# A change to a kernel

A Trainium2 kernel in Tile. Each change is traced through the code before it is run; then its result is given, and at the end why.

## The inputs

From the reference program:

~~~python
D_MODEL = 1024
BATCH = 1
SEQ = 1024
DEPTH = 1
CTX_LEN = 256
GRID_W = 64
D_SSM = D_MODEL
SSM_HEADDIM = 64
SSM_HEADS = D_SSM // SSM_HEADDIM
SSM_GROUPS = 2
D_STATE = 128
D_CONV = 5
CHUNK = 128
D_POOL = D_MODEL
POOL_WINDOWS = (2, 4, 8, 16)
POOL_GROUP = D_POOL // len(POOL_WINDOWS)
D_MIX = D_SSM + D_POOL
D_XBC = D_SSM + 2 * SSM_GROUPS * D_STATE
D_IN_PROJ = D_SSM + D_XBC + 2 * SSM_HEADS + D_POOL
D_FF = 4 * D_MODEL
EPS = 1e-6
IN_SPLITS = (D_SSM, D_SSM + D_XBC, D_SSM + D_XBC + 2 * SSM_HEADS)
kernel_name = "hybrid_ssd_pool_dit_block"
_first_inputs = setup_inputs
_narrow_inputs = setup_inputs
~~~

The reference program's inputs, by name, type and shape:

~~~text
x: float32 [1, 1024, 1024]
c: float32 [1, 1024]
ctx: float32 [1, 256, 1024]
c_ctx: float32 [1024]
w_ada: float32 [1, 1024, 6144]
b_ada: float32 [1, 6144]
pre_mix_g: float32 [1, 1024]
post_mix_g: float32 [1, 1024]
pre_mlp_g: float32 [1, 1024]
post_mlp_g: float32 [1, 1024]
w_in: float32 [1, 1024, 3616]
conv_w: float32 [1, 5, 1536]
conv_b: float32 [1, 1536]
dt_bias: float32 [1, 2, 16]
a_log: float32 [1, 2, 16]
d_skip: float32 [1, 16]
ssm_norm_w: float32 [1, 1024]
pool_w: float32 [1, 4, 256, 256]
pool_scale: float32 [1, 1024]
w_out: float32 [1, 2048, 1024]
w_mlp1: float32 [1, 1024, 4096]
w_mlp2: float32 [1, 4096, 1024]
~~~

## The kernel

This version passes the check below. Parts that the changes do not touch are left out, as marked.

~~~python
from contextlib import ExitStack
import numpy as np
import concourse.bass as bass
import concourse.tile as tile
from concourse import mybir
F32 = mybir.dt.float32
F32R = mybir.dt.float32r
AF = mybir.ActivationFunctionType
ALU = mybir.AluOpType
PSUM = bass.MemoryType.PSUM
DRAM = bass.MemoryType.DRAM
P = 128
KT = 8
T = 1024
TB = 512
TC = 256
NB = T // TB
NCL = T // P
NCC = TC // P
H = 16
GW = 64
GR = T // GW
EPS = 1e-6
WINDOWS = (2, 4, 8, 16)
_VEC = {}
_NV = 0
# ... lines 27 to 32 left out
_MATS = ("ident", "U", "L", "SU", "SL", "ones", "c1024", "c512", "sel")
PX, PB, PC, PZ, PU = 0, 8, 10, 12, 20
def hybrid_block(ctx, tc, A):
    nc = tc.nc
    ve, ac, gp, pe, sy = nc.vector, nc.scalar, nc.gpsimd, nc.tensor, nc.sync
    class Pool:
        def __init__(self, stack, name, bufs, width=TB, nsq=4, **kw):
            kw.setdefault("reuse_waits", "tile")
            self.pool = stack.enter_context(tc.tile_pool(name=name, bufs=bufs, **kw))
            self.width, self.nsq = width, nsq
        def tile(self, *a, **kw):
            return self.pool.tile(*a, **kw)
    def new_pool(stack, name, bufs, **kw):
        return Pool(stack, name, bufs, **kw)
    const = ctx.enter_context(tc.tile_pool(name="const", bufs=1))
    dram = ctx.enter_context(tc.tile_pool(name="dram", bufs=1, space=DRAM))
    psd = ctx.enter_context(tc.tile_pool(name="psd", bufs=3, space=PSUM))
    psy = ctx.enter_context(tc.tile_pool(name="psy", bufs=1, space=PSUM))
    psm = ctx.enter_context(tc.tile_pool(name="psm", bufs=2, space=PSUM))
    poolA = ctx.enter_context(tc.tile_pool(name="poolA", bufs=4))
    wp = ctx.enter_context(tc.tile_pool(name="wp", bufs=2))
    def dense_ps(name):
        return psd.tile([P, TB], F32, tag="d", name=name)
    def pair_ps(name):
        return psm.tile([P, 2, TB], F32, tag="m", name=name)
    def misc_ps(name):
        return pair_ps(name)[:, 0]
    def stt(out, in0, s, in1, op0, op1):
        return ve.scalar_tensor_tensor(out=out, in0=in0, scalar=s, in1=in1, op0=op0, op1=op1)
    def stt_acc(out, a, b, total):
        return ve.scalar_tensor_tensor(out=out, in0=a, scalar=1.0, in1=b, op0=ALU.mult, op1=ALU.mult,
                                accum_out=total)
    def tt(out, a, b, op, eng=ve):
        eng.tensor_tensor(out=out, in0=a, in1=b, op=op)
    def act(out, in_, f, bias=0.0, scale=1.0):
        return ac.activation(out=out, in_=in_, func=f, bias=bias, scale=scale)
    def after(ins, prev):
        tc.add_manual_dep(
            ins.ins, prev.ins.name,
            mybir.DependencyInfo(mybir.DependencyClass.NoSync, mybir.DependencyReason.DATA),
            reason="order")
        return ins
    def ln_exp_tables():
        tc.keep_in_program_order(ac.preload_act_table_set("natural_log_exp_and_others"))
    vec = const.tile([P, _NV], F32, name="vec")
    sy.dma_start(vec, A["vec"])
    mats = const.tile([P, len(_MATS), P], F32, name="mats")
    sy.dma_start(mats, A["mats"])
    eps = const.tile([P, 1], F32, name="eps")
# ... lines 82 to 84 left out
    M = {n: mats[:, i, :] for i, n in enumerate(_MATS)}
    def V(name, i=0, n=None):
        a, b = _VEC[name]
        return vec[:, a + i : (b if n is None else a + i + n)]
    def load_raw(src, k=KT):
        raw = wp.tile([P, KT, P], F32, tag="raw", name="raw")
        sy.dma_start(raw[:, :k], src)
        return raw, k
    last_split = [None]
    def split_raw(raw, k=KT):
        hi = wp.tile([P, KT, P], F32R, tag="whi", name="whi")
        last_split[0] = act(hi[:, :k], raw[:, :k], AF.Copy)
        lo = wp.tile([P, KT, P], F32R, tag="wlo", name="wlo")
        tt(lo[:, :k], raw[:, :k], hi[:, :k].bitcast(F32), ALU.subtract)
        return hi, lo
    W = A["w_in"]
    order = [W[PB], W[PB + 1]] + [W[PX + m] for m in range(8)]
# ... lines 102 to 113 left out
    def fetch_raw(upto):
        while len(raws) < min(upto, len(order)):
            src = order[len(raws)]
            if isinstance(src, tuple):
                raws.append(load_raw(A["pool_w"][src[1]].rearrange("p m k c -> p (m k) c"), 4))
            else:
                raws.append(load_raw(src))
    def fetch(upto):
        while len(loaded) < min(upto, len(order)):
            fetch_raw(len(loaded) + 1)
            loaded.append(split_raw(*raws[len(loaded)]))
    def next_piece(ahead=1):
        i = used[0]
        used[0] += 1
        fetch(i + 1 + ahead)
        return loaded[i]
    last_mm = [None]
    def mm3(out, w, rhs, k0=0, kn=KT, rk0=0, start=True, stop=True, cols=None):
        whi, wlo = w
        rhi, rlo = rhs
        c = slice(None) if cols is None else cols
        for k in range(kn):
            a, b = whi[:, k0 + k, :], wlo[:, k0 + k, :]
            r, s = rhi[:, rk0 + k, c], rlo[:, rk0 + k, c]
            ins = pe.matmul(out, a, r, start=start and k == 0, stop=False)
            first = ins if k == 0 else first
            pe.matmul(out, a, s, start=False, stop=False)
            last_mm[0] = pe.matmul(out, b, r, start=False, stop=stop and k == kn - 1)
        return first
    def split(src, hi, lo):
        act(hi, src, AF.Copy)
        tt(lo, src, hi.bitcast(F32), ALU.subtract)
    class SumSq:
        def __init__(self, n, nk, name, pool):
            self.pair = pair_ps(name)
            self.ps = self.pair[:, 0]
            self.n, self.nk, self.k, self.q, self.pool = n, nk, 0, [], pool
        def tmp(self):
            return self.pool.tile([P, self.pool.width], F32, tag="sq", name="sq", bufs=self.pool.nsq)[:, : self.n]
        def add(self, src, later=False, sq=None):
            sq = self.tmp() if sq is None else sq
            ins = act(sq, src, AF.Square)
            self.q.append(sq)
            if len(self.q) == 4 and not later:
                self.round()
            return ins
        def round(self):
            mms = [pe.matmul(self.ps[32 * g : 32 * g + 32, : self.n], M["ones"][:, :32], self.q[g],
                             start=self.k == 0, stop=self.k + 4 == self.nk) for g in range(4)]
            self.q = []
            self.k += 4
            return mms[0]
        def rstd(self, comb, r=None):
# ... lines 167 to 172 left out
            if r is None:
                r = self.pool.tile([P, self.pool.width], F32, tag="rs_r", name="rs_r", bufs=1)[:, :n]
# ... lines 175 to 180 left out
    def modulated(src, r, G, sh, hi, lo, pool):
        n = src.shape[-1]
        t = pool.tile([P, pool.width], F32, tag="modt", name="modt", bufs=2)[:, :n]
        stt(t, src, G, r, ALU.mult, ALU.mult)
        act(hi, t, AF.Identity, bias=sh)
        return stt(lo, t, sh, hi.bitcast(F32), ALU.add, ALU.subtract)
    ada1 = const.tile([P, 16, 2], F32, name="ada1")
    G1 = const.tile([P, 8, 2], F32, name="G1")
    ada2 = const.tile([P, 32], F32, name="ada2")
    dtb = const.tile([P, 2, H], F32, name="dtb")
    aneg = const.tile([P, 2, H], F32, name="aneg")
    esR = ctx.enter_context(ExitStack())
    hctx = new_pool(esR, "hctx", 1, side="right")
    hc_hi = hctx.tile([P, KT, TC], F32R, name="hc_hi")
    hc_lo = hctx.tile([P, KT, TC], F32R, name="hc_lo")
# ... lines 196 to 198 left out
    cs = stW.tile([P, 8, 32], F32, name="cs")
# ... lines 200 to 202 left out
    xc = stW.tile([P, KT, TC], F32, name="xc")
    sy.dma_start(xc, A["ctxT"])
    wada = []
    for j in range(4):
        for hf in range(2):
            w = stW.tile([P, 4, TB], F32, tag="wada", name="wada", bufs=4)
# ... lines 209 to 216 left out
    def ada_mm(j):
        ps = dense_ps("adaps")
        for k in range(KT):
            g = k % 4
            last = pe.matmul(ps[32 * g : 32 * g + 32, :], cs[:, k, :], wada[2 * j + k // 4][:, k % 4, :],
                             start=k < 4, stop=k >= 4)
        ada_last.append(last)
        row = stW.tile([P, TB], F32, tag="row", name="row", bufs=2)
        act(row, ps, AF.Copy)
        return row
# ... lines 227 to 250 left out
    def ctx_early(j):
        for i in range(2):
            first = mm3(early[i][:, :TC], loaded[i], hc, k0=2 * j, kn=2, rk0=2 * j, start=j == 0, stop=j == 3)
            if i == 0 and j == 0:
                after(first, ada_last[3])
# ... lines 256 to 264 left out
    for b in range(NB):
        x_t = st0.tile([P, KT, TB], F32, name=f"xb{b}")
# ... lines 267 to 273 left out
    h_hi = [poolA.tile([P, KT, TB], F32R, tag="A", name=f"h_hi{b}") for b in range(NB)]
    h_lo = [poolA.tile([P, KT, TB], F32R, tag="A", name=f"h_lo{b}") for b in range(NB)]
    hb = [(h_hi[b], h_lo[b]) for b in range(NB)]
    last_exp, x_done = [None], [None]
    def x_norm():
        for b in range(NB):
# ... lines 280 to 288 left out
            for k in range(KT):
                x_done[0] = modulated(xb[b][:, k, :], r, G1[:, k, 0:1], ada1[:, k, 0:1], h_hi[b][:, k, :],
                          h_lo[b][:, k, :], st0)
                if k % 2:
                    yield
    def step(g, n=1):
        for _ in range(n):
            next(g, None)
# ... lines 297 to 306 left out
    w_l = ssd.tile([P, 2, NCL, H], F32, name="w_l")
    et_l = ssd.tile([P, NCL, 2, H], F32, name="et_l")
    LH = ssd.tile([P, KT, 2, P], F32R, name="LH")
    RH = [ssd.tile([P, TB], F32R, name=f"RH{i}") for i in range(2)]
    NSL = ssd.tile([P, P], F32R, name="NSL")
    NSU = ssd.tile([P, P], F32R, name="NSU")
    Ir = ssd.tile([P, P], F32R, name="Ir")
    w_c = ssd.tile([P, 2, NCC, H], F32, name="w_c")
    et_c = ssd.tile([P, 2, NCC, H], F32, name="et_c")
    s0_d = dram.tile([KT, P, 2, P], F32, name="s0_d")
    rows_d = dram.tile([H, 2, NCL, P], F32, name="rows_d")
    rh_d = dram.tile([H, 2, 2, NCL, P], F32, name="rh_d")
    lh_d = dram.tile([H, 2, NCL, 4, P], F32, name="lh_d")
    yg_d = dram.tile([KT, P, T], F32, name="yg_d")
    def dt_dense(hl, n, out):
        ps = dense_ps("dt_ps")
        for k in range(KT):
            g = k % 4
            o = ps[32 * g : 32 * g + 32, :n]
            pe.matmul(o, wdt[:, k, :], hl[0][:, k, :].bitcast(F32), start=k < 4, stop=False)
        for k in range(KT):
            g = k % 4
            o = ps[32 * g : 32 * g + 32, :n]
            pe.matmul(o, wdt[:, k, :], hl[1][:, k, :].bitcast(F32), start=False, stop=k >= 4)
        act(out, ps[:, :n], AF.Copy)
    def dt_chain(raws, nch, w_o, et_o, lat, pool):
        nn = nch * H
        sh = [P, 2, nch, H]
        def new(name):
            return pool.tile(sh, F32, name=name, tag=name)
        def fl(t):
            return t.rearrange("p a b c -> p (a b c)")
# ... lines 339 to 366 left out
        if lat:
# ... lines 368 to 373 left out
            rows = pool.tile([P, 2, P], F32, name="rows")
            ldt = pool.tile([P, 2, P], F32, name="ldt")
            act(rows, pa[:, 0, : 2 * P].rearrange("p (a b) -> p a b", a=2), AF.Copy)
            act(ldt, pa[:, 1, : 2 * P].rearrange("p (a b) -> p a b", a=2), AF.Copy)
            rsp = pool.tile([P, 2, 2, P], F32R, name="rsp")
            bsp = pool.tile([P, 2, 4, P], F32R, name="bsp")
# ... lines 380 to 406 left out
    def conv_taps(pad, n, i, out, center=None):
        w0, _ = _VEC["conv_w"]
        def wc(j):
            return vec[:, w0 + i * 5 + j : w0 + i * 5 + j + 1]
        if center is None:
            first = ve.tensor_scalar(out=out, in0=pad[:, 2 : 2 + n], scalar1=wc(2), scalar2=V("conv_b", i, 1),
                                     op0=ALU.mult, op1=ALU.add)
            after(first, x_done[0])
        for j in (0, 1, 3, 4):
            stt(out, pad[:, j : j + n], wc(j), out, ALU.mult, ALU.add)
    def conv_center(ps, i, out):
        w0, _ = _VEC["conv_w"]
        act(out, ps, AF.Identity, bias=V("conv_b", i, 1), scale=vec[:, w0 + i * 5 + 2 : w0 + i * 5 + 3])
# ... lines 420 to 423 left out
    wdt = cp.tile([P, KT, 32], F32, name="wdt")
    sy.dma_start(wdt, A["w_dt"])
    padc = cp.tile([P, 10, TC + 4], F32, name="padc")
    ve.memset(padc[:, :, 0:2], 0.0)
    ve.memset(padc[:, :, TC + 2 : TC + 4], 0.0)
    Bc = cp.tile([P, 2, NCC, P], F32, name="Bc")
# ... lines 430 to 438 left out
    dtr_c = cp.tile([P, TC], F32, name="dtr_c")
    dt_dense(hc, TC, dtr_c)
    for _ in xn:
# ... lines 442 to 444 left out
    Btok = ssb.tile([P, 2, NCL, P], F32, name="Btok")
    Cf = ssb.tile([P, 2, T], F32, name="Cf")
    CB = ssb.tile([P, 2, NCL, P], F32, name="CB")
    def ctx_work():
        ch = dt_chain(dtr_c, NCC, w_c, et_c, False, cp)
        fs = {}
        def feat(i):
            f = cp.tile([P, TC], F32, tag="cfeat", name="cfeat", bufs=10)
            conv_taps(padc[:, i], TC, (8, 9, 0, 1, 2, 3, 4, 5, 6, 7)[i], f)
            after(act(f, f, AF.Silu), last_exp[0])
            fs[i] = f
        def flip(i):
# ... lines 457 to 464 left out
            xt = cp.tile([P, TC], F32, tag="cxt", name="cxt", bufs=2)
            act(xt, pt[:, :TC], AF.Copy)
            xw = cp.tile([P, 2, NCC, P], F32, tag="cxw", name="cxw", bufs=3)
# ... lines 468 to 475 left out
        def states(i):
# ... lines 477 to 482 left out
            sf = cp.tile([P, 2, P], F32, tag="csf", name="csf", bufs=2)
# ... lines 484 to 505 left out
    def dense_blocks(w, evict, order_=(0, 1)):
        for b in order_:
            ps = dense_ps("dn")
            mm3(ps, w, hb[b])
            evict(b, ps)
    esL = ctx.enter_context(ExitStack())
    lp = new_pool(esL, "lp", 1)
    padl = [lp.tile([P, T + 4], F32, name=f"padl{i}") for i in range(2)]
# ... lines 514 to 516 left out
    Bf = lp.tile([P, 2, T], F32, name="Bf")
    dtr = lp.tile([P, T], F32, name="dtr_l")
    ind = lp.tile([P, TB], F32, name="ind")
# ... lines 520 to 525 left out
        after(act(t, M[n], AF.Copy, scale=sc), last_exp[0])
# ... lines 527 to 529 left out
    def lat_bc(i, w, blocks, pad):
        out = Bf[:, i] if i < 2 else Cf[:, i - 2]
        def ev(b, ps):
            act(pad[:, 2 + b * TB : 2 + (b + 1) * TB], ps, AF.Copy)
            conv_center(ps, 8 + i, out[:, b * TB : (b + 1) * TB])
        dense_blocks(w, ev, blocks)
    def lat_conv(i, pad):
        out = Bf[:, i] if i < 2 else Cf[:, i - 2]
        conv_taps(pad, T, 8 + i, out, True)
        act(out, out, AF.Silu)
# ... lines 540 to 556 left out
    for _ in lat_dt:
        pass
    for _ in cw:
# ... lines 560 to 581 left out
    pad = xp.tile([P, T + 4], F32, name="padx")
    ve.memset(pad[:, 0:2], 0.0)
    ve.memset(pad[:, T + 2 : T + 4], 0.0)
    def xs_tokens(m, f):
        xt = xp2.tile([P, NCL, P], F32, tag="xst", name="xst")
        xw = xp.tile([P, NCL, 2, P], F32, tag="xw", name="xw")
# ... lines 588 to 602 left out
    def xs_states(m, xw):
        g = m // 4
        S = xp.tile([P, NCL - 1, 2, P], F32, tag="S", name="S")
        S0 = xp2.tile([P, 2, P], F32, tag="S0", name="S0")
        sy.dma_start(S0, s0_d[m])
        for j0 in (0, 4):
            st = pair_ps("st").rearrange("p a (b q) -> p (a b) q", q=256)
# ... lines 610 to 625 left out
    def state_in(S, d, cc):
        j = cc - 1 if d == 0 else NCL - 2 - cc
        return S[0][:, d] if j < 0 else S[1][:, j, d]
    def load_rows(m, b):
        rh = RH[(2 * m + b) % 2]
        bs = slice(4 * b, 4 * b + 4)
        for l in range(2):
            gp.dma_start(rh[l : P : 32, :], rh_d[2 * m : 2 * m + 2, :, l, bs, :].rearrange("h d c t -> (h d) (c t)"))
        E = xp2.tile([P, 2, TB], F32, tag="E", name="E")
        for hh in range(2):
            sy.dma_start(
                E[hh * 64 : (hh + 1) * 64].rearrange("p d (c t) -> p d c t", t=P),
                rows_d[2 * m + hh : 2 * m + hh + 1, :, bs, :].broadcast_to([64, 2, 4, P]),
            )
        return rh, E
    def decays(m, b, rh, D):
        pa = [pair_ps("arg") for _ in range(2)]
        for d, mask in ((0, NSL), (1, NSU)):
            for hh in range(2):
                pe.matmul(pa[hh][:, d], mask, Ir.unsqueeze(1).broadcast_to([P, 4, P]), start=True, stop=False)
        for hh in range(2):
            for d in range(2):
                g = 32 * (2 * hh + d)
                pe.matmul(pa[hh][:, d], LH[g : g + 18, m, b], rh[g : g + 18, :], start=False, stop=True)
        for hh in range(2):
            act(D[:, hh], pa[hh], AF.Exp)
    def mats_y(m, b, D):
        g = m // 4
        tt(D[:, :, 0], D[:, :, 0], D[:, :, 1], ALU.add)
        for hh in range(2):
            tt(D[:, hh, 0], D[:, hh, 0],
               CB[:, g, 4 * b : 4 * b + 4].rearrange("p c t -> p (c t)"), ALU.mult)
    def off_out(m, b, S, E):
        g = m // 4
        po = pair_ps("off")
        for c in range(4):
            cc = b * 4 + c
            for d in range(2):
                pe.matmul(po[:, d, c * P : (c + 1) * P], state_in(S, d, cc), Cf[:, g, cc * P : (cc + 1) * P],
                          start=True, stop=True)
        tt(E, po, E, ALU.mult)
        tt(E[:, 0], E[:, 0], E[:, 1], ALU.add)
    def y_out(m, b, D, E, xt, xsf, zs):
        yp = psy.tile([P, TB], F32, tag="y", name="y")
# ... lines 670 to 680 left out
    crow = xp.tile([P, 1024], F32, name="crow")
    sy.dma_start(crow, A["c_row"].broadcast_to([P, 1024]))
    act(crow, crow, AF.Silu)
    c_d = dram.tile([1, 1024], F32, name="c_d")
    sy.dma_start(c_d, crow[0:1, :])
    def ada_rest(i, wt, crow):
        sy.dma_start(wt, A["w_ada2"][i])
        return stt_acc(wt, wt, crow, ada2[:, i : i + 1])
    pv = None
    for m in range(9):
# ... lines 691 to 695 left out
        if m < 8:
            w = next_piece()
            f = xp2.tile([P, T], F32, tag="xsf", name="xsf")
            def ev(b, ps):
                act(pad[:, 2 + b * TB : 2 + (b + 1) * TB], ps, AF.Copy)
                conv_center(ps, m, f[:, b * TB : (b + 1) * TB])
            dense_blocks(w, ev, (0,))
        if pv is not None:
            D = xp.tile([P, 2, 2, TB], F32, tag="D", name="D")
# ... lines 705 to 710 left out
        if pv is not None:
# ... lines 712 to 714 left out
            for i in range(2 * q, 2 * q + 2):
                ada_rest(i, xp.tile([P, 1024], F32, tag="wa2", name="wa2"), crow)
        if m < 8:
            act(f, f, AF.Silu)
        if pv is not None:
            D = xp.tile([P, 2, 2, TB], F32, tag="D", name="D")
# ... lines 721 to 723 left out
        if m < 8:
            w = next_piece()
            zs = xp2.tile([P, T], F32, tag="zs", name="zs")
# ... lines 727 to 734 left out
        if m < 8:
            S = xs_states(m, xw)
# ... lines 737 to 740 left out
    Gm = const.tile([P, 8], F32, name="Gm")
    G2 = const.tile([P, 8], F32, name="G2")
    Gf = const.tile([P, 8], F32, name="Gf")
# ... lines 744 to 748 left out
    def y_tile(i, name, dt=F32):
        return yq.tile([P, 4, TB], dt, tag=f"y{i}", name=name)
    BG = [(b, g) for b in range(NB) for g in range(2)]
    yn = {}
    d_d = dram.tile([KT, P, T], F32, name="d_d")
    o_d = dram.tile([NB, P, KT, TB], F32, name="o_d")
# ... lines 755 to 762 left out
    edge = up.tile([P, 4, GR + GW], F32, name="edge")
    WM = WINDOWS[-1]
    BOX = GR * GW
# ... lines 766 to 774 left out
        rs = []
# ... lines 776 to 796 left out
    def box_tile(name, l):
        return ux.tile([P, BOX], F32, tag=("ra", "rb")[l % 2], name=name)
    def box_input(gi, w):
# ... lines 800 to 802 left out
        cu_t = cup.tile([P, GR * (GW + WM - 1)], F32, tag="cu", name="cu")
# ... lines 804 to 807 left out
        def ev(b, ps):
            act(cu[:, b * 8 : (b + 1) * 8, h2 : h2 + GW], ps.rearrange("p (a b) -> p a b", b=GW), AF.Copy)
        dense_blocks(w, ev)
        return cu
    def box_diff(gi, m, cu):
# ... lines 813 to 816 left out
        ru_t = up.tile([P, (GR + WM - 1) * GW], F32, tag="ru", name="ru")
# ... lines 818 to 837 left out
        dv = up.tile([P, GR, GW], F32, tag="dv", name="dv")
        ncl = GW // nh
        for hf in range(nh):
            cs_ = slice(hf * ncl, (hf + 1) * ncl)
            src, n = ru[:, :, cs_], GR + wd - 1
            for l in range(lev):
                s_ = 1 << l
                n -= s_
                if l == lev - 1:
                    dst = dv[:, :, cs_]
                else:
                    dst = box_tile("br", l)[:, : n * ncl].rearrange("p (a b) -> p a b", b=ncl)
                tt(dst, src[:, 0:n, :], src[:, s_ : s_ + n, :], ALU.add)
                src = dst
        for a, b in ((0, h2), (GR - h2 + 1, GR)):
            if a < b:
# ... lines 854 to 856 left out
    def out_ssm(m):
        w = next_piece()
        for b in range(NB):
            ps = dense_ps("mixp")
            mm3(ps, w, yn[b, 0], kn=4, stop=False)
            mm3(ps, w, yn[b, 1], k0=4, kn=4, start=False)
            t = sg.tile([P, TB], F32, tag="sg", name="sg")
            act(t, ps, AF.Copy)
            sy.dma_start(o_d[b][:, m], t)
    def pool_mm(gi):
        w = next_piece()
        for b in range(NB):
            dr = dp.tile([P, 2, TB], F32, tag="dr", name="dr")
            sy.dma_start(dr, d_d[2 * gi : 2 * gi + 2, :, b * TB : (b + 1) * TB].rearrange("k p t -> p k t"))
            dh = dp.tile([P, 2, TB], F32R, tag="dh", name="dh")
            dl = dp.tile([P, 2, TB], F32R, tag="dl", name="dl")
            split(dr, dh, dl)
            ps = pair_ps("pw")
            for mm in range(2):
                m = gi * 2 + mm
# ... lines 877 to 880 left out
    yn_steps = y_norm()
    step(yn_steps)
    sy.dma_start(edge.rearrange("p a b -> p (a b)"), A["edge"].broadcast_to([P, 4 * (GR + GW)]))
    box = []
    pm = None
    nu = 0
    for kind, i in units:
        if kind == "u":
            gi = i // 2
            box.append((gi, i, box_input(gi, next_piece())))
            nu += 1
            if nu > 1:
                box_diff(*box.pop(0))
            if nu in (2, 3, 4):
                step(yn_steps, (0, 0, 5, 2, 3)[nu])
            if nu == 3:
                esY.close()
                ux = new_pool(esU, "ux", 1)
        elif kind == "o":
            out_ssm(i)
            if box and nu == 8:
                box_diff(*box.pop(0))
        else:
            if pm is None:
                esK.close()
                esU.close()
                pm = [(poolA.tile([P, KT, TB], F32R, tag="A", name=f"pm_hi{b}"),
                       poolA.tile([P, KT, TB], F32R, tag="A", name=f"pm_lo{b}")) for b in range(NB)]
                esD = ctx.enter_context(ExitStack())
                dp = new_pool(esD, "dp", 2, side="right")
                crow2 = dp.tile([P, 1024], F32, name="crow2", bufs=1)
                sy.dma_start(crow2, c_d.broadcast_to([P, 1024]))
            pool_mm(i)
            for j in range(16 + 2 * i, 18 + 2 * i):
                ada_rest(j, dp.tile([P, 1024], F32, tag="wa2", name="wa2"), crow2)
# ... lines 916 to 920 left out
    poolB = new_pool(ctx, "poolB", 2)
    t3 = new_pool(ctx, "t3", 1)
    zp = new_pool(ctx, "zp", 1)
    esX = ctx.enter_context(ExitStack())
    wx = new_pool(esX, "wx", 1, side="right")
    x1_d = dram.tile([NB, P, KT, TB], F32, name="x1_d")
    hid_d = [dram.tile([P, 8, 4, TB], F32, name=f"hid_d{c}") for c in range(4)]
    def z_tile(i, name, dt=F32):
        return zp.tile([P, KT, TB], dt, tag="Z" + i, name=name)
    def z_op(i):
        return zp.tile([P, 2, 4, TB], F32R, tag="Z" + i, name="hop")
    def a_op():
        return poolA.tile([P, 2, 4, TB], F32R, tag="A", name="hop")
    def split_op(op, src):
        act(op[:, 0], src, AF.Copy)
        tt(op[:, 1], src, op[:, 0].bitcast(F32), ALU.subtract)
    mix = [z_tile("ab"[b], f"mix{b}") for b in range(NB)]
    for b in range(NB):
        for h0 in (0, 2, 4, 6):
            sy.dma_start(mix[b][:, h0 : h0 + 2], o_d[b][:, h0 : h0 + 2])
    xr = []
    for b in range(NB):
        xr.append(poolB.tile([P, KT, TB], F32, tag="B", name="xr"))
# ... lines 944 to 946 left out
    def ada_load(j):
        sy.dma_start(gt[:, 1 + j % 3], A["w_ada2"][24 + j])
    def ada_sum(j):
        wt = gt[:, 1 + j % 3]
        stt_acc(wt, wt, gt[:, 0], ada2[:, 24 + j : 25 + j])
    mix_ssq = [None, None]
    def out_pool(m, blocks):
        w = next_piece()
        for b in blocks:
            ps = dense_ps("mixp")
            mm3(ps, w, pm[b])
            tt(mix[b][:, m], mix[b][:, m], ps, ALU.add)
    def mix_norm(b):
        ssq = mix_ssq[b]
        r = ssq.rstd("c1024")
        yield
        ssq = SumSq(TB, KT, "xms", t3)
        for half in range(2):
            for k in range(4 * half, 4 * half + 4):
# ... lines 966 to 973 left out
        for k in range(KT):
            stt(xr[b][:, k], mix[b][:, k], G2[:, k : k + 1], r, ALU.mult, ALU.mult)
            act(xr[b][:, k], xr[b][:, k], AF.Identity, bias=sh2[:, k : k + 1])
            if k % 4 == 3 and b == 0:
                hop[b, k // 4] = a_op()
                split_op(hop[b, k // 4], xr[b][:, k - 3 : k + 1])
                yield
        if b:
            hop[1, 0] = z_op("b")
            split_op(hop[1, 0], xr[b][:, 0:4])
            yield
            split_op(hop[1, 1], xr[b][:, 4:8])
    hop = {}
    def step_(g, n=1):
        for _ in range(n):
            if g is not None:
                next(g, None)
    for j in range(2):
        ada_load(j)
    for m in (0, 1):
        out_pool(m, (0, 1))
    mix_ssq[0] = SumSq(TB, KT, "mms", t3)
    for m in range(2, 8):
        out_pool(m, (0,))
        for k in (0, 1) if m == 2 else (m - 1,):
            mix_ssq[0].add(mix[0][:, k])
        ada_sum(m - 2)
        ada_load(m)
    n0 = mix_norm(0)
    mix_ssq[1] = SumSq(TB, KT, "mms", t3)
    for m in range(2, 8):
        out_pool(m, (1,))
        if m == 2:
            mix_ssq[0].add(mix[0][:, 7])
            ada_sum(6)
            ada_sum(7)
        step(n0, (0, 0, 1, 2, 1, 2, 0, 0)[m])
        if m == 6:
            for _ in n0:
# ... lines 1013 to 1020 left out
    ORDER = (1, 2, 6, 5, 7, 3, 4)
    BLK = {1: 0, 2: 1, 3: 2, 5: 3, 6: 4, 7: 5, 4: 6}
    def wload(src):
        if wraw:
            r1 = wp.tile([P, KT, P], F32, tag="raw", name="raw")
        else:
            r1 = wx.tile([P, KT, P], F32, tag="raw2", name="raw2", bufs=2)
        sy.dma_start(r1, src[0])
        r2 = wx.tile([P, KT, P], F32, tag="raw2", name="raw2", bufs=2)
        sy.dma_start(r2, src[1])
        return r1, r2
    def wsplit(i, src):
        if i < 3:
            o = wx.tile([P, 2, 4, P], F32R, tag="wx", name="wop", bufs=3)
        else:
            o = wp.tile([P, 2, 4, P], F32R, tag=("whi", "wlo")[(i - 3) % 2], name="wop")
        split_op(o, src)
        return o
    def wgen(raw, out):
        r1, r2 = raw
        a11, a12, a21, a22 = r1[:, 0:4], r1[:, 4:8], r2[:, 0:4], r2[:, 4:8]
        s2 = t3.tile([P, 4, P], F32, tag="s2", name="s2")
        tt(a21, a11, a21, ALU.subtract)
        tt(s2, a22, a21, ALU.subtract)
        out[1] = wsplit(0, a11)
        yield
        tt(a11, a11, s2, ALU.add)
        out[2] = wsplit(1, a12)
        yield
        tt(a12, a12, s2, ALU.subtract)
        out[6] = wsplit(2, s2)
        yield
        out[5] = wsplit(3, a11)
        yield
        out[7] = wsplit(4, a21)
        yield
        out[3] = wsplit(5, a12)
        yield
        out[4] = wsplit(6, a22)
        yield
    S1 = [(c, j) for c in range(4) for j in range(4)][3:]
    S2 = [(c, o) for c in range(4) for o in range(4)][:-2]
    srcs = [(A["w_mlp1"][8 * c + j], A["w_mlp1"][8 * c + 4 + j]) for c, j in S1]
    srcs += [(A["w_mlp2"][c, o], A["w_mlp2"][c, o + 4]) for c, o in S2]
    wraw, wops, at = [], [], [0]
    def wraw_upto(n):
        while len(wraw) < min(n, len(srcs)):
            wraw.append(wload(srcs[len(wraw)]))
    def next_gen():
        i = len(wops)
        if i == len(srcs):
            return None
        wraw_upto(i + 1)
        wops.append({})
        return wgen(wraw[i], wops[i])
    def mm_op(ps, w, h, start):
        for k in range(4):
            a, b_ = w[:, 0, k], w[:, 1, k]
            r, s = h[:, 0, k], h[:, 1, k]
            pe.matmul(ps, a, r, start=start and k == 0, stop=False, skip_group_check=not start)
            pe.matmul(ps, a, s, start=False, stop=False, skip_group_check=not start)
            pe.matmul(ps, b_, r, start=False, stop=k == 3, skip_group_check=not start)
    def s_pair(w, ops, evac, beside):
        x = dense_ps("sx")
        yw = pair_ps("syw")
        y, v = yw[:, 0], yw[:, 1]
        bank = {1: x, 6: x, 7: x, 4: x, 5: y, 3: y, 2: v}
        gen = next_gen()
        for p in ORDER:
            mm_op(bank[p], w[p], ops[p], p in (1, 5, 2))
            evac(p, bank[p])
            step_(gen)
            beside(p)
            if p == 1:
                wraw_upto(len(wops) + 1)
    def mm_plain(w, b):
        ps = dense_ps("m1")
        for kh in range(2):
            o = hop[b, kh]
            mm3(ps, w, (o[:, 0], o[:, 1]), k0=4 * kh, kn=4, start=kh == 0, stop=kh == 1)
        return ps
    def relu2(out, ps):
        act(out, ps, AF.Relu)
        act(out, out, AF.Square)
    hd = z_tile("a", "hid0")
    n1 = mix_norm(1)
    hop5 = a_op()
    hop[1, 1] = a_op()
    held = []
    for i in range(6):
        held.append((i, mm_plain(next_piece(), 0)))
        step(n1)
        if i:
            relu2(hd[:, held[0][0]], held[0][1])
            held.pop(0)
    for _ in n1:
        pass
    relu2(hd[:, 5], held[0][1])
    for p in range(3):
        gp.dma_start(hid_d[0][:, 0:2, p], hd[:, 2 * p : 2 * p + 2])
    h0, h1 = xr
    lo4, hi4 = slice(0, 4), slice(4, 8)
    wraw_upto(1)
    gen0 = next_gen()
    step_(gen0)
    def hm_sums():
        tt(h0[:, lo4], h1[:, lo4], h0[:, lo4], ALU.subtract)
        split_op(hop5, h0[:, lo4])
        yield
        tt(h1[:, lo4], h1[:, hi4], h1[:, lo4], ALU.subtract)
        yield
        tt(h1[:, hi4], h1[:, hi4], h0[:, lo4], ALU.subtract)
        yield
        tt(h0[:, hi4], h0[:, hi4], h1[:, hi4], ALU.subtract)
        yield
    hs = hm_sums()
    stg = z_tile("c", "stg")
    def t_sums(b11, b12, b21, b22, t):
        tt(t[:, 0], b12, b11, ALU.subtract)
        tt(t[:, 2], b22, b12, ALU.subtract)
        tt(t[:, 1], b22, t[:, 0], ALU.subtract)
        tt(t[:, 3], b21, t[:, 1], ALU.subtract)
    for p in range(3):
        for i in range(2):
            ps = mm_plain(next_piece(), 1)
            step_(hs)
            relu2(stg[:, (7, 0)[i]], ps)
        if p == 1:
            step_(gen0, 2)
        t_sums(hd[:, 2 * p], stg[:, 7], hd[:, 2 * p + 1], stg[:, 0], stg[:, 1:5])
        gp.dma_start(hid_d[0][:, 2:7, p], stg[:, 0:5])
    hops = {1: hop[0, 0], 2: hop[0, 1], 3: hop[1, 1], 5: hop5}
    hops[6] = z_op("b")
    split_op(hops[6], h1[:, hi4])
    step_(gen0, 4)
    wraw_upto(2)
    hops[7] = z_op("a")
    split_op(hops[7], h1[:, lo4])
    hops[4] = z_op("c")
    split_op(hops[4], h0[:, hi4])
    late = [None]
    def hidden(c, j):
        st = poolB.tile([P, KT, TB], F32, tag="B", name="stage")
        keep = {}
        def snap(ps):
            t = t3.tile([P, TB], F32, tag="sq", name="snap", bufs=4)
            act(t, ps, AF.Copy)
            return t
        def sq(k):
            act(st[:, k], st[:, k], AF.Relu)
            act(st[:, k], st[:, k], AF.Square)
        def evac(p, ps):
            if p in (1, 6, 5):
                keep[p] = snap(ps)
            elif p == 2:
                tt(st[:, 0], keep[1], ps, ALU.add)
                sq(0)
            elif p == 7:
                tt(st[:, 2], keep[5], ps, ALU.add)
                sq(2)
            elif p == 3:
                tt(st[:, 7], keep[6], ps, ALU.add)
                sq(7)
            else:
                relu2(st[:, 1], ps)
        def finish():
            t_sums(st[:, 0], st[:, 7], st[:, 1], st[:, 2], st[:, 3:7])
            n = 8 if c == 3 else 7
            gp.dma_start(hid_d[c][:, 0:n, j], st[:, 0:n])
        return evac, finish
    slots = {}
    def refill(c, p):
        o = a_op() if p in (1, 2, 5, 3) else z_op({6: "b", 7: "a", 4: "c"}[p])
        load_op(o, c, BLK[p])
        slots[p] = o
    def load_op(o, c, blk):
        for k in range(4):
            s = t3.tile([P, TB], F32, tag="sq", name="hraw", bufs=4)
            sy.dma_start(s, hid_d[c][:, blk, k])
            act(o[:, 0, k], s, AF.Copy)
            tt(o[:, 1, k], s, o[:, 0, k].bitcast(F32), ALU.subtract)
    done = None
    for i, (c, j) in enumerate(S1):
        evac, finish = hidden(c, j)
        prev_done = done
        last = i == len(S1) - 1
        def beside(p):
            if p == 1 and prev_done:
                prev_done()
            if last and p not in (3, 4):
                refill(0, p)
        s_pair(wops[i], hops, evac, beside)
        done = finish
    done()
    refill(0, 3)
    refill(0, 4)
    acc = [poolB.tile([P, KT, TB], F32, tag="B", name=f"acc{b}") for b in range(NB)]
    def add_up(t, ps, first):
        if first:
            act(t, ps, AF.Copy)
        else:
            tt(t, t, ps, ALU.add)
    for i, (c, o) in enumerate(S2):
        a11, a12, a21, a22 = (acc[b][:, m] for m in (o, o + 4) for b in range(NB))
        def evac(p, ps):
            t = {1: a11, 2: a11, 6: a12, 3: a12, 7: a22, 5: a22, 4: a21}[p]
            add_up(t, ps, c == 0 and p in (1, 6, 5, 4))
        ops = dict(slots)
        def beside(p):
            if o == 3:
                refill(c + 1, p)
        s_pair(wops[len(S1) + i], ops, evac, beside)
    esX.close()
    fin = new_pool(ctx, "fin", 1, side="right")
    x1 = [fin.tile([P, KT, TB], F32, tag="x1", name="x1"), None]
    sy.dma_start(x1[0], x1_d[0])
    b12 = z_op("c")
    fops = {(0, 0): slots[1], (0, 1): slots[2], (1, 0): b12, (1, 1): slots[3]}
    wq = [zp.tile([P, 2, 2, KT, P], F32R, tag="Z" + i, name="wq") for i in "ba"]
    MO = (0, 4, 1, 5, 2, 6, 3, 7)
    def final(b, cols):
        n = cols.stop - cols.start
        ssq = SumSq(n, KT, "fms", t3)
        def finished(m):
            ssq.add(acc[b][:, m, cols])
            act(acc[b][:, m, cols], acc[b][:, m, cols], AF.Copy, scale=Gf[:, m : m + 1])
        for i, m in enumerate(MO[4:]):
            w = wq[i // 2][:, i % 2]
            if b == 0:
                raw, _ = load_raw(A["w_mlp2"][3, m])
                act(w[:, 0], raw, AF.Copy)
                tt(w[:, 1], raw, w[:, 0].bitcast(F32), ALU.subtract)
            ps = dense_ps("m2")[:, :n]
            for kh in range(2):
                op = fops[b, kh]
                mm3(ps, (w[:, 0], w[:, 1]), (op[:, 0], op[:, 1]), k0=4 * kh, kn=4, start=kh == 0,
                    stop=kh == 1, cols=cols)
            if i < 2:
                finished(MO[2 * i])
                finished(MO[2 * i + 1])
            tt(acc[b][:, m, cols], acc[b][:, m, cols], ps, ALU.add)
            yield
            if i == 1:
                finished(MO[4])
                finished(MO[5])
            if i > 1:
                finished(m)
        r = ssq.rstd("c1024")
        for h0 in range(0, KT, 2):
            ks = slice(h0, h0 + 2)
            a = acc[b][:, ks, cols]
            tt(a, a, r.unsqueeze(1).broadcast_to([P, 2, n]), ALU.mult)
            tt(a, a, x1[b][:, ks, cols], ALU.add)
            sy.dma_start(A["out"][b][:, ks, cols], a)
            yield
    parts = [final(0, slice(0, TB)), final(1, slice(0, 256)), final(1, slice(256, 512))]
    step(parts[0], 2)
    load_op(b12, 3, 7)
    step(parts[0], 2)
    x1[1] = poolA.tile([P, KT, TB], F32, tag="A", name="x1")
    sy.dma_start(x1[1], x1_d[1])
    for prev_p, p in zip(parts, parts[1:]):
        for m in range(4):
            step(p)
            step(prev_p)
    for _ in parts[2]:
        pass
def _pieces(w):
    k, n = w.shape
    return np.ascontiguousarray(w.reshape(k // P, P, n // P, P).transpose(2, 1, 0, 3))
def _cols(v):
    return np.ascontiguousarray(v.reshape(-1, P).T)
# ... lines 1293 to 1342 left out
def kernel(**inputs):
# ... lines 1344 to 1347 left out
    aps = {
        k: nc.dram_tensor("in_" + k, v.shape, mybir.dt.from_np(v.dtype), kind="ExternalInput").ap()
        for k, v in a.items()
    }
    aps["out"] = nc.dram_tensor("out_0", (NB, P, KT, TB), F32, kind="ExternalOutput").ap()
# ... lines 1353 to 1358 left out
~~~

## The check

Each version is built for the chip and then run in the instruction-level simulator with its race detector on. The run must end, and the outputs must be finite and agree with the reference within bounds. A version can fail by a data race, a semaphore race, a deadlock, NaN or inf, wrong values, a read of memory that it has not written, or a refusal by the build. The simulator fills memory that was never written with NaN and refuses most reads of bytes that still belong to an earlier tile. Tile gives a tile its slot at its first write; tiles of one tag take their slots in the order in which the code first writes them, while other ready work may be reordered; a deadlock over slots is found when the kernel is built. The race detector takes semaphore waits and drains, with what follows from them, as order. Queue order serves between TensorE's matmuls and transposes, except in the row-tile case below; on another engine it does not order a compute instruction's write after an earlier compute instruction's read, whatever the distance. It also counts as data races, when nothing orders them, two engines on one PSUM bank and 32-partition quadrant, reads included; two matmuls from different row tiles of one tiling mode into one bank and quadrant; and two Pool instructions in which different Q7 cores both read or both write the same 16 partitions, the cores being counted from each operand's start partition. A wait on an engine's compute instruction covers its earlier compute instructions. Most reads of SBUF or PSUM bytes last written under another tensor's name are refused, padding included.

## Change 1, to the kernel above

~~~diff
--- before.py
+++ after.py
@@ -1029,50 +1029,61 @@
         r2 = wx.tile([P, KT, P], F32, tag="raw2", name="raw2", bufs=2)
         sy.dma_start(r2, src[1])
         return r1, r2
-    def wsplit(i, src):
+    nsplit = [0]
+    def wsplit(src):
+        i = nsplit[0] % 7
+        nsplit[0] += 1
         if i < 3:
             o = wx.tile([P, 2, 4, P], F32R, tag="wx", name="wop", bufs=3)
         else:
             o = wp.tile([P, 2, 4, P], F32R, tag=("whi", "wlo")[(i - 3) % 2], name="wop")
         split_op(o, src)
         return o
-    def wgen(raw, out):
-        r1, r2 = raw
+    def wgen(i):
+        r1, r2 = wraw[i]
+        out = wops[i]
         a11, a12, a21, a22 = r1[:, 0:4], r1[:, 4:8], r2[:, 0:4], r2[:, 4:8]
-        s2 = t3.tile([P, 4, P], F32, tag="s2", name="s2")
+        out[1] = wsplit(a11)
         tt(a21, a11, a21, ALU.subtract)
+        s2 = t3.tile([P, 4, P], F32, tag=("s2", "rs_r")[i % 2], name="s2")
         tt(s2, a22, a21, ALU.subtract)
-        out[1] = wsplit(0, a11)
         yield
         tt(a11, a11, s2, ALU.add)
-        out[2] = wsplit(1, a12)
+        out[2] = wsplit(a12)
         yield
         tt(a12, a12, s2, ALU.subtract)
-        out[6] = wsplit(2, s2)
-        yield
-        out[5] = wsplit(3, a11)
-        yield
-        out[7] = wsplit(4, a21)
-        yield
-        out[3] = wsplit(5, a12)
-        yield
-        out[4] = wsplit(6, a22)
+        out[6] = wsplit(s2)
+        yield
+        out[5] = wsplit(a11)
+        yield
+        out[7] = wsplit(a21)
+        yield
+        out[3] = wsplit(a12)
+        yield
+        out[4] = wsplit(a22)
         yield
     S1 = [(c, j) for c in range(4) for j in range(4)][3:]
     S2 = [(c, o) for c in range(4) for o in range(4)][:-2]
     srcs = [(A["w_mlp1"][8 * c + j], A["w_mlp1"][8 * c + 4 + j]) for c, j in S1]
     srcs += [(A["w_mlp2"][c, o], A["w_mlp2"][c, o + 4]) for c, o in S2]
-    wraw, wops, at = [], [], [0]
+    groups = [(0, 1)] + [(i,) for i in range(2, 11)] + [(i, i + 1) for i in range(11, len(srcs), 2)]
+    seq = [(i, p) for gr in groups for p in ORDER for i in gr]
+    wraw, wops, wg, at = [], {}, {}, [0]
     def wraw_upto(n):
         while len(wraw) < min(n, len(srcs)):
             wraw.append(wload(srcs[len(wraw)]))
-    def next_gen():
-        i = len(wops)
-        if i == len(srcs):
-            return None
-        wraw_upto(i + 1)
-        wops.append({})
-        return wgen(wraw[i], wops[i])
+    def next_op():
+        if at[0] == len(seq):
+            return
+        i, p = seq[at[0]]
+        at[0] += 1
+        if p == 1:
+            wraw_upto(i + 1)
+            wops[i] = {}
+            wg[i] = wgen(i)
+        next(wg[i], None)
+        if p == 4:
+            wraw_upto(i + 3)
     def mm_op(ps, w, h, start):
         for k in range(4):
             a, b_ = w[:, 0, k], w[:, 1, k]
@@ -1080,19 +1091,19 @@
             pe.matmul(ps, a, r, start=start and k == 0, stop=False, skip_group_check=not start)
             pe.matmul(ps, a, s, start=False, stop=False, skip_group_check=not start)
             pe.matmul(ps, b_, r, start=False, stop=k == 3, skip_group_check=not start)
-    def s_pair(w, ops, evac, beside):
-        x = dense_ps("sx")
-        yw = pair_ps("syw")
-        y, v = yw[:, 0], yw[:, 1]
-        bank = {1: x, 6: x, 7: x, 4: x, 5: y, 3: y, 2: v}
-        gen = next_gen()
+    def s_group(gr, ops, evacs, beside):
+        bank = {}
+        for i in gr:
+            x = dense_ps("sx")
+            yw = pair_ps("syw")
+            y, v = yw[:, 0], yw[:, 1]
+            bank[i] = {1: x, 6: x, 7: x, 4: x, 5: y, 3: y, 2: v}
         for p in ORDER:
-            mm_op(bank[p], w[p], ops[p], p in (1, 5, 2))
-            evac(p, bank[p])
-            step_(gen)
-            beside(p)
-            if p == 1:
-                wraw_upto(len(wops) + 1)
+            for i, evac in zip(gr, evacs):
+                mm_op(bank[i][p], wops[i].pop(p), ops[p], p in (1, 5, 2))
+                evac(p, bank[i][p])
+                next_op()
+                beside(p, i == gr[-1])
     def mm_plain(w, b):
         ps = dense_ps("m1")
         for kh in range(2):
@@ -1121,8 +1132,7 @@
     h0, h1 = xr
     lo4, hi4 = slice(0, 4), slice(4, 8)
     wraw_upto(1)
-    gen0 = next_gen()
-    step_(gen0)
+    next_op()
     def hm_sums():
         tt(h0[:, lo4], h1[:, lo4], h0[:, lo4], ALU.subtract)
         split_op(hop5, h0[:, lo4])
@@ -1146,24 +1156,30 @@
             step_(hs)
             relu2(stg[:, (7, 0)[i]], ps)
         if p == 1:
-            step_(gen0, 2)
+            wraw_upto(2)
+            for _ in range(2):
+                next_op()
         t_sums(hd[:, 2 * p], stg[:, 7], hd[:, 2 * p + 1], stg[:, 0], stg[:, 1:5])
         gp.dma_start(hid_d[0][:, 2:7, p], stg[:, 0:5])
     hops = {1: hop[0, 0], 2: hop[0, 1], 3: hop[1, 1], 5: hop5}
     hops[6] = z_op("b")
     split_op(hops[6], h1[:, hi4])
-    step_(gen0, 4)
-    wraw_upto(2)
+    next_op()
+    next_op()
+    hops[4] = z_op("c")
+    split_op(hops[4], h0[:, hi4])
     hops[7] = z_op("a")
     split_op(hops[7], h1[:, lo4])
-    hops[4] = z_op("c")
-    split_op(hops[4], h0[:, hi4])
-    late = [None]
-    def hidden(c, j):
+    next_op()
+    next_op()
+    def hidden(c, j, apart):
         st = poolB.tile([P, KT, TB], F32, tag="B", name="stage")
         keep = {}
-        def snap(ps):
-            t = t3.tile([P, TB], F32, tag="sq", name="snap", bufs=4)
+        def snap(p, ps):
+            if p == 1 and apart:
+                t = t3.tile([P, TB], F32, tag="sq", name="snap", bufs=4)
+            else:
+                t = st[:, {1: 0, 6: 7, 5: 2}[p]]
             act(t, ps, AF.Copy)
             return t
         def sq(k):
@@ -1171,7 +1187,7 @@
             act(st[:, k], st[:, k], AF.Square)
         def evac(p, ps):
             if p in (1, 6, 5):
-                keep[p] = snap(ps)
+                keep[p] = snap(p, ps)
             elif p == 2:
                 tt(st[:, 0], keep[1], ps, ALU.add)
                 sq(0)
@@ -1188,48 +1204,75 @@
             n = 8 if c == 3 else 7
             gp.dma_start(hid_d[c][:, 0:n, j], st[:, 0:n])
         return evac, finish
-    slots = {}
-    def refill(c, p):
-        o = a_op() if p in (1, 2, 5, 3) else z_op({6: "b", 7: "a", 4: "c"}[p])
-        load_op(o, c, BLK[p])
-        slots[p] = o
-    def load_op(o, c, blk):
+    slots, queue = {}, []
+    def op_pieces(o, c, blk):
         for k in range(4):
             s = t3.tile([P, TB], F32, tag="sq", name="hraw", bufs=4)
             sy.dma_start(s, hid_d[c][:, blk, k])
+            queue.append((o, k, s))
+    def convert(n):
+        for o, k, s in queue[:n]:
             act(o[:, 0, k], s, AF.Copy)
             tt(o[:, 1, k], s, o[:, 0, k].bitcast(F32), ALU.subtract)
-    done = None
-    for i, (c, j) in enumerate(S1):
-        evac, finish = hidden(c, j)
-        prev_done = done
-        last = i == len(S1) - 1
-        def beside(p):
-            if p == 1 and prev_done:
-                prev_done()
-            if last and p not in (3, 4):
-                refill(0, p)
-        s_pair(wops[i], hops, evac, beside)
-        done = finish
-    done()
-    refill(0, 3)
-    refill(0, 4)
+        del queue[:n]
+    class Refill:
+        def __init__(self):
+            self.ready, self.n, self.todo = [], 0, 0
+        def start(self, c):
+            self.c, self.todo = c, 7
+        def __call__(self, p, freed):
+            if queue:
+                convert(2 if self.n % 2 == 0 else 1)
+                self.n += 1
+            if self.todo and freed:
+                self.ready.append(p)
+                self.todo -= 1
+            if self.ready and not queue:
+                p = self.ready.pop(0)
+                o = a_op() if p in (1, 2, 5, 3) else z_op({6: "b", 7: "a", 4: "c"}[p])
+                op_pieces(o, self.c, BLK[p])
+                slots[p] = o
+    refill = Refill()
+    done = []
+    for gr in groups:
+        if gr[0] >= len(S1):
+            break
+        hid = [hidden(*S1[i], i == 0 or len(gr) == 2 and i == gr[1]) for i in gr]
+        first, ends = list(done), [h[1] for h in hid]
+        done = ends
+        if gr[-1] == len(S1) - 1:
+            refill.start(0)
+        def beside(p, last):
+            if first:
+                first.pop(0)()
+            if p == 4 and len(ends) == 2:
+                ends.pop(0)()
+            refill(p, last)
+        s_group(gr, hops, [h[0] for h in hid], beside)
+    for d in done:
+        d()
     acc = [poolB.tile([P, KT, TB], F32, tag="B", name=f"acc{b}") for b in range(NB)]
     def add_up(t, ps, first):
         if first:
             act(t, ps, AF.Copy)
         else:
             tt(t, t, ps, ALU.add)
-    for i, (c, o) in enumerate(S2):
+    def adder(c, o):
         a11, a12, a21, a22 = (acc[b][:, m] for m in (o, o + 4) for b in range(NB))
         def evac(p, ps):
             t = {1: a11, 2: a11, 6: a12, 3: a12, 7: a22, 5: a22, 4: a21}[p]
             add_up(t, ps, c == 0 and p in (1, 6, 5, 4))
-        ops = dict(slots)
-        def beside(p):
-            if o == 3:
-                refill(c + 1, p)
-        s_pair(wops[len(S1) + i], ops, evac, beside)
+        return evac
+    class Slots:
+        def __getitem__(self, p):
+            return slots[p]
+    for gr in groups:
+        if gr[0] < len(S1):
+            continue
+        c, o = S2[gr[0] - len(S1)]
+        if o == 2:
+            refill.start(c + 1)
+        s_group(gr, Slots(), [adder(*S2[i - len(S1)]) for i in gr], refill)
     esX.close()
     fin = new_pool(ctx, "fin", 1, side="right")
     x1 = [fin.tile([P, KT, TB], F32, tag="x1", name="x1"), None]
@@ -1274,8 +1317,11 @@
             sy.dma_start(A["out"][b][:, ks, cols], a)
             yield
     parts = [final(0, slice(0, TB)), final(1, slice(0, 256)), final(1, slice(256, 512))]
-    step(parts[0], 2)
-    load_op(b12, 3, 7)
+    op_pieces(b12, 3, 7)
+    step(parts[0], 1)
+    convert(2)
+    step(parts[0], 1)
+    convert(2)
     step(parts[0], 2)
     x1[1] = poolA.tile([P, KT, TB], F32, tag="A", name="x1")
     sy.dma_start(x1[1], x1_d[1])
~~~

### Trace

1. Hunks in order.
- `wsplit` picks its tag from `nsplit % 7` (wx ×3, then whi, wlo, whi, wlo). `wgen(i)` splits a11 first; s2 alternates tags "s2" and "rs_r".
- `groups`, `seq` and `next_op` replace `next_gen`; raw loads after p==4 go up to `i + 3`.
- `s_group` takes one psd tile and one psm pair per member and interleaves members per p.
- Prologue: 1+2+2+2 `next_op` calls; `wraw_upto(2)` earlier; hops[4] split before hops[7].
- `snap` writes into `st` planes unless p==1 and `apart`.
- `op_pieces`, `convert`, `Refill` stagger the operand reloads (tags sq, A, Za/Zb/Zc).
- The S1 and S2 loops run over groups; S2 reads `slots` live.
- The tail loads b12 in pieces.

2. Counts. len(S1)=13, len(S2)=14, srcs=27. Groups: (0,1), singles 2..10, pairs (11,12), (13,14) … (25,26). S1 ends at (11,12), so S2 is seven pairs. seq has 189 entries, and production runs 7 ahead of consumption in the same order. Entry n+7 reuses the slot class of entry n and is written after matmul n is traced. wx has 3 slots for classes 0..2; whi and wlo have 2 each. The ring closes. Prologue: classes 3 and 4 (whi, wlo) are written after the last `mm_plain`, so the `next_piece` users are finished.

3. s2 algebra. Old: a21=a11−a21, s2=a22−a21, split a11. New: split a11 first, then the same two ops. a11 is unmodified until after the first yield, so the values agree. Tag rs_r holds [P,TB] fp32 = 2048 B; s2 is 4·128·4 = 2048 B. In a pair one index is even and one odd, so the two s2 tiles use different tags. wgen(1) writes rs_r after `for _ in n1` has finished with r; `final` takes rs_r after all wgens. No cycle there. Whether `rstd`'s `bufs=1` matches the pool default: t3 has bufs 1, so it does.

4. Raw slots. raw2 has bufs=2; tag raw in wp has 2. wraw[0] is (raw2, raw2), since `wraw` is empty on the first call. wraw[1] is (raw, raw2). So wraw[1]'s r2 is a third raw2 tile and needs a slot held by wraw[0]. Does wraw[0] release one before wraw[1] is needed? seq starts (0,1),(1,1),(0,2),(1,2),(0,6),(1,6),(0,5),(1,5),(0,7),(1,7),(0,3),(1,3),(0,4),(1,4).

5. Release of wraw[0]. r1 (a11, a12) is last read by `out[3] = wsplit(a12)`, entry 10, (0,3). r2 is last read by `wsplit(a22)`, entry 12. So the first raw2 slot frees after entry 10. Entry 1, (1,1), contains `out[1] = wsplit(a11)`, which reads r1 (tag raw), and `tt(a21, a11, a21)` plus s2, which read r2 and wait for that slot. Tile may reorder ready work, so the question is whether entry 10 depends on wraw[1]'s r2.

6. Dependencies of entry 10. Its class is 10%7=3, tag whi, slots 2. whi tiles in order: entries 3, 5, 10, 12. Tiles of one tag are first written in code order, so entry 10 follows entry 3 and entry 5, and needs a slot freed by one of them.
- Entry 5 is (1,6): `out[6] = wsplit(s2)` of wgen(1), class 5, (5−3)%2=0, tag whi. Its first write `act(op[:, 0], src)` reads s2 of wgen(1).
- That s2 is `tt(s2, a22, a21)`, reading r2 of wraw[1].
- r2 of wraw[1] waits for a raw2 slot, released after entry 10 (or 12, also whi).

The chain: entry 10's first write comes after entry 5's first write (tag order), entry 5 needs s2(1), s2(1) needs the r2(1) DMA, and that DMA needs entry 10 or entry 12 done. Entry 12, class 5, whi, is also behind entry 5. This is a cycle.

7. Is there a line that breaks it? `wload` is printed in full: `if wraw: r1 = wp.tile(... "raw")` else raw2, then `r2 = wx.tile(..., tag="raw2", bufs=2)`. `wraw` is defined empty at `wraw, wops, wg, at = [], {}, {}, [0]`, and the first `wraw_upto(1)` evaluates `wload` before `append`, so both tiles of wraw[0] are raw2. The diff does not touch `wload`. In the passing code wgen(0) ran all seven steps (1+2+4) before `wraw_upto(2)`, so both slots were releasable. Even without the tag order, entry 10 needs a whi slot: entry 3 is (1,2), splitting a12 of r1(1), freed by matmul (1,2), which is possible; so the slot alone would not bind, but the first-write order for the tag does. Entry 10 is also traced after matmul 3 only, yet the tile order still places it behind entry 5. The pool wx is built with `reuse_waits="tile"`, and it creates no third slot.

8. Space. A third raw2 slot is not requested; wx keeps 2×4 KiB raw2 and 3×4 KiB wx. No growth of note anywhere; s2 on rs_r shares an existing slot.

9. PSUM per pair. Two psd tiles of 3 and two psm pairs of 2. Each member has its own x, y, v banks; `start` on p in (1,5,2) falls on distinct banks. A following group's pair waits on evacuation of p=3, which is traced earlier. Closed.

10. Snap into `st`. keep[1]=st[:,0], keep[6]=st[:,7], keep[5]=st[:,2], each added in place to the same plane, same values as before. poolB has 2 slots: group (0,1) waits on xr releases, which come after the hops splits in the prologue. At (11,12) member 11 writes st at p=1 while st(10) is live; finish(10) runs at the first `beside`; member 12 is `apart` and first writes st at p=2. Closed.

11. Later raw loads. For pair (11,12): `wraw_upto(i + 3)` at p==4 loads two sets with raw ×2 and raw2 ×2, which fit once earlier sets finish. Only the first pair carries three raw2 tiles.

12. Refill, briefly. A reload takes three calls (2,1,1 pieces with n running parity; 2+1+2 on others). In pair (11,12), 14 calls: p=1 ready at call 2, loaded; next loads about every 3 calls, so about 1, 2, 6, 5, part of 7 are issued before S2. In S2 the remaining ones continue, two calls per p: p=7 is read at the 9th matmul, 3 at the 11th, 4 at the 13th, after their conversions. `Refill` during S1 reads hid_d[0], written long before. For c=3 it reads blocks j=3 from finish(12), traced earlier. The last pair (25,26) is S2[12]=(3,0), o=0, so no restart; slots 1, 2, 3 are ready for `fops`. No fault is established here.

13. Weighing. The raw2/whi cycle of steps 5–7 sits in printed lines, holds on every schedule, and arises at build time, before any simulated access. A slot deadlock found by the build is the forecast.

Verdict before the run: it deadlocks (chance of passing: 6 in 100).

### Result

The version deadlocked.

~~~text
DeadlockException: Deadlock detected!
Tile raw2_6482 (needed by I-6483, InstDMACopy from kernel.py::1030) is waiting for a slot of tag 'raw2' (without tag= or offset=, a tile's tag is its name) of pool 'wx' (bufs=2); all of that tag's slots are held by raw2_6326, raw2_6328.
Tile raw_6716 (needed by I-6717, InstDMACopy from kernel.py::1028) is waiting for a slot of tag 'raw' (without tag= or offset=, a tile's tag is its name) of pool 'wp' (bufs=2); all of that tag's slots are held by raw_6480, raw_6696.
If the tiles on a line above must be live at the same time, raise bufs= for their tag or give some of them another tag.
  line 1399, in kernel: with tile.TileContext(nc) as tc, ExitStack() as ctx:
~~~

## Trying a fix

Steps 4 to 7 found this: raw2_6326 and raw2_6328 are both tiles of wraw[0], and raw2_6482 is wraw[1]'s r2, loaded at line 1030. Tag raw's raw_6716, behind raw_6480 and raw_6696, is a later set's r1, stalled by the same cycle.

~~~diff
--- before.py
+++ after.py
@@ -1027,5 +1027,8 @@
             r1 = wx.tile([P, KT, P], F32, tag="raw2", name="raw2", bufs=2)
         sy.dma_start(r1, src[0])
-        r2 = wx.tile([P, KT, P], F32, tag="raw2", name="raw2", bufs=2)
+        if len(wraw) == 1:
+            r2 = wp.tile([P, KT, P], F32, tag="raw", name="raw")
+        else:
+            r2 = wx.tile([P, KT, P], F32, tag="raw2", name="raw2", bufs=2)
         sy.dma_start(r2, src[1])
         return r1, r2
@@ -1156,5 +1159,5 @@
             step_(hs)
             relu2(stg[:, (7, 0)[i]], ps)
-        if p == 1:
+        if p == 2:
             wraw_upto(2)
             for _ in range(2):
~~~

The first pair then has two raw2 and two raw tiles, without more space. Set 1 now loads after the last next_piece, so no piece needs a raw slot behind it; sets 2 and 3 reuse slots read last by entries 10 to 13, traced before their loads. The risk is a left-out piece still prefetched on raw, or a race or deadlock in the refills or tail that the build had hidden. A pass is likelier than not. Chance of passing: 77 in 100.

The patched version passed the check.

The run confirms that the two hunks together end the deadlock, and the check found no race or other fault behind it; the patched version was not run on a chip. It does not test either hunk alone, so the move to `p == 2` is unproven by itself. The patch cures the fault. It gives up the earlier load of set 1, with entries 1 and 2. `bufs=3` on raw2 is another place, not tried here, if 4 KiB per partition is free.

## Why change 1 failed

Tiles that must be live together need as many slots in their tag, as the message advises; and, by the check's rule, tiles of one tag are first written in code order, so a release can be held up behind the waiting tile. In the kernel before the change all seven steps of `gen0` were traced before `wraw_upto(2)`, and none of them needed set 1.

On a chip. The build stops while the instructions are being ordered, so no program exists and nothing reaches a chip.

The trace in hindsight. Steps 4 to 6 decided it. The message confirms the raw2 wait but does not show the whi link; that link follows from the printed lines and the tag order, and the pass of the patched version agrees with it.

Step 12 is false in one count: "2+1+2 on others". A reload has four pieces, converted as 2+1+1 or 1+2+1 in turn; three calls each still holds. Its "part of 7" is also short: all four pieces of p=7 are issued at call 14, before S2.

Step 7's remark on `reuse_waits="tile"` holds: the message still counts two slots. Step 3's remark on r rested on left-out lines of `rstd` and `mix_norm`. The trace named no second fault, and the run showed none.

To carry over. When a change interleaves two generators that used to run one after the other, count per pool tag the tiles now live together against `bufs`, special first-iteration branches included. Then check whether each holder's last reader comes, by tag order or by a data dependency, behind work that needs the waiting tile.
